# A change to a kernel

A Trainium2 kernel in raw Bass. Each change is traced through the code before it is run; then its result is given, and at the end why.

## The inputs

From the reference program:

~~~python
D_MODEL = 2048
BATCH = 1
SEQ = 256
DEPTH = 2
D_MIX = D_MODEL
D_POOL = D_MIX // 2
POOL_WINDOWS = (2, 4, 8, 16)
N_POOL_GROUPS = len(POOL_WINDOWS)
POOL_C = D_POOL // N_POOL_GROUPS
N_HEADS = 8
NOPE_DIM = 128
ROPE_DIM = 64
V_DIM = 128
D_ATT = N_HEADS * V_DIM
Q_LORA = D_MODEL // 4
KV_LORA = D_MODEL // 4
ROPE_THETA = 10000.0
Q_BLOCK = 128
D_IN = D_POOL + Q_LORA + KV_LORA + ROPE_DIM
D_FF = 5632
CONV_W = 3
PLE_DIM = 256
EPS = 1e-6
kernel_name = 'hybrid_pool_mla_convffn_ple'
_drawn_inputs = setup_inputs
def setup_inputs(seed: int = 0) -> dict:
    key = jax.random.key(seed)
    ks = jax.random.split(key, 24)
    f32 = jnp.float32
    def nrm(k, shape, fan_in):
        return jax.random.normal(k, shape, f32) * (fan_in ** -0.5)
    def gain(k, shape):
        return 1.0 + 0.02 * jax.random.normal(k, shape, f32)
    return {
        'x': jax.random.normal(ks[0], (BATCH, SEQ, D_MODEL), f32),
        'p': jax.random.normal(ks[1], (DEPTH, BATCH, SEQ, PLE_DIM), f32),
        'positions': jnp.broadcast_to(jnp.arange(SEQ, dtype=jnp.int32), (BATCH, SEQ)),
        'norm_mix_g': gain(ks[2], (DEPTH, D_MODEL)),
        'w_in': nrm(ks[3], (DEPTH, D_MODEL, D_IN), D_MODEL),
        'pool_w': nrm(ks[4], (DEPTH, N_POOL_GROUPS, POOL_C, POOL_C), POOL_C),
        'pool_scale': gain(ks[5], (DEPTH, D_POOL)),
        'q_norm_g': gain(ks[6], (DEPTH, Q_LORA)),
        'w_uq': nrm(ks[7], (DEPTH, Q_LORA, N_HEADS * (NOPE_DIM + ROPE_DIM)), Q_LORA),
        'kv_norm_g': gain(ks[8], (DEPTH, KV_LORA)),
        'w_ukv': nrm(ks[9], (DEPTH, KV_LORA, N_HEADS * (NOPE_DIM + V_DIM)), KV_LORA),
        'w_out': nrm(ks[10], (DEPTH, D_MIX, D_MODEL), D_MIX),
        'norm_ffn_g': gain(ks[11], (DEPTH, D_MODEL)),
        'w_up': nrm(ks[12], (DEPTH, D_MODEL, 2 * D_FF), D_MODEL),
        'conv_w': nrm(ks[13], (DEPTH, CONV_W, D_FF), CONV_W),
        'conv_b': 0.01 * jax.random.normal(ks[14], (DEPTH, D_FF), f32),
        'w_down': nrm(ks[15], (DEPTH, D_FF, D_MODEL), D_FF),
        'norm_ple_g': gain(ks[16], (DEPTH, D_MODEL)),
        'w_ple': nrm(ks[17], (DEPTH, PLE_DIM, D_MODEL), PLE_DIM),
        'w_ple_gate': nrm(ks[18], (DEPTH, D_MODEL, D_MODEL), D_MODEL),
        'final_norm_g': gain(ks[19], (D_MODEL,)),
    }
def setup_inputs(seed=0):
    import zlib
    import numpy as np
    out = dict(_drawn_inputs(seed))
    spreads = {}
    factors = {'norm_mix_g': 3.844,
     'pool_scale': 3.944,
     'q_norm_g': 8.0,
     'kv_norm_g': 8.0,
     'norm_ffn_g': 3.499,
     'conv_b': 8.0,
     'norm_ple_g': 8.0,
     'final_norm_g': 2.917}
    for name, (base, spread) in spreads.items():
        noise = np.random.default_rng([zlib.crc32(name.encode()), seed]).standard_normal(out[name].shape)
        drawn = base * np.exp(spread * noise) if base else spread * noise
        out[name] = __import__('jax').numpy.asarray(drawn.astype(out[name].dtype))
    for name, factor in factors.items():
        out[name] = (out[name] * factor).astype(out[name].dtype)
    return out
~~~

## The kernel

This version passes the check below. Parts that the changes do not touch are left out, as marked.

~~~python
from contextlib import ExitStack
import numpy as np
import concourse.bass as bass
from concourse import mybir
P = 128
F32 = mybir.dt.float32
F32R = mybir.dt.float32r
I32 = mybir.dt.int32
ACT = mybir.ActivationFunctionType
ALU = mybir.AluOpType
POOL_WINDOWS = (2, 4, 8, 16)
HEADS, NOPE, ROPE, VDIM = 8, 128, 64, 128
# ... lines 13 to 22 left out
BLK = 512
LATE = (6, 6, 4)
T_BANKS = 4
# ... lines 26 to 31 left out
def layer_plan(d_model, d_ff):
# ... lines 33 to 49 left out
    for name, n in (("mix", kt // 2), ("cq", 2), ("kr", 1), ("ckv", 2), ("diff", 4), ("qrope", 2),
                    ("heads", 3 * HEADS), ("ffn_norm", kt // 2), ("rows", ROWS_JOBS), ("ffn", 4 + JOB_UNIT * (units - 1)),
# ... lines 52 to 71 left out
            last[block[name] + i] = 2 * chunk[name] + m
    for i in range(n_blk):
        last[block["ple"] - n_blk + i] = 2 * (chunk["ple"] - n_blk + i) + 1
    return dict(last=last, n_blk=n_blk, units=units, kt=kt, chunk=chunk, chunks=c, block=block, blocks=b, job=job, jobs=j)
# ... lines 76 to 89 stand in the diff
          w_out, norm_ffn_g, w_up, conv_w, conv_b, w_down, norm_ple_g, w_ple, w_ple_gate, final_norm_g, out):
    L, D, _ = w_in.shape
    S = x.shape[1]
    D_FF = w_down.shape[1]
    D_POOL = pool_scale.shape[1]
# ... lines 95 to 98 left out
    N_BLK, UNITS, KT = plan["n_blk"], plan["units"], plan["kt"]
    CH, BL, JB = plan["chunk"], plan["block"], plan["job"]
    CHUNKS, BLOCKS, JOBS = plan["chunks"], plan["blocks"], plan["jobs"]
    LKT = LORA // P
    PKT = D_POOL // P
# ... lines 104 to 108 left out
    assert 3 * LW <= HALF and sum(LATE) == KT
    assert TT == 2 and LORA == BLK and D_POOL == 2 * BLK and PLE == 2 * P and LKT == 4
    assert CHUNKS % RAW_SLOTS == 0 and 2 * CHUNKS % HALF_SLOTS == 0 and UNIT_CHUNKS % RAW_SLOTS == 0
    assert BLOCKS % 2 == 0 and JOBS % T_BANKS == 0 and JB["ffn"] % T_BANKS == 0 and BL["ffn"] % 2 == 0
    JS, JT, JY = head_jobs(JB["heads"])
# ... lines 114 to 116 left out
    TURNS = JOBS - POOL_JOBS - (ROWS_JOBS - 1) - FFN_JOBS - (P_JOBS - 1)
    def turned(l, job):
        n = job
        for name, skipped in (("diff", POOL_JOBS), ("rows", ROWS_JOBS - 1), ("ffn", FFN_JOBS), ("p", P_JOBS - 1)):
            if job > JB[name]:
                n -= skipped
        return TURNS * l + (n + 1)
# ... lines 124 to 126 left out
    TAP = [POOL_S + PKT + t * FKT for t in range(3)]
# ... lines 128 to 131 left out
    ROWS_G = 3 * KT + PKT
    with ExitStack() as ctx:
        def sb(name, shape, dt=F32, scope=ctx):
            return scope.enter_context(nc.sbuf_tensor(name, shape, dt))
        def sem(name):
            return ctx.enter_context(nc.semaphore(name))
# ... lines 138 to 152 left out
        xb = (sb("xb_hi", [P, KT, S], F32R), sb("xb_lo", [P, KT, S], F32R))
# ... lines 154 to 183 left out
        with ExitStack() as scope:
# ... lines 185 to 192 left out
                qr_tmp = sb("qr_tmp", [P, 2, BLK // 2], scope=early)
            v = (sb("v_hi", [P, TT, HEADS * VDIM], F32R, scope=scope),
                 sb("v_lo", [P, TT, HEADS * VDIM], F32R, scope=scope))
            q_both = sb("q_both", [P, HEADS // 2, 2, S], F32R, scope=scope)
            with ExitStack() as early:
                u_pool = [sb(f"u_pool{i}", [P, 4, PAD + S], scope=early) for i in range(2)]
            prob = sb("prob", [P, 2, 3 * P], scope=scope)
            pt = (sb("pt_hi", [P, 3 * P], F32R, scope=scope), sb("pt_lo", [P, 3 * P], F32R, scope=scope))
        with ExitStack() as scope:
            gate_f = sb("gate_f", [P, 4, S], scope=scope)
            up_f = sb("up_f", [P, 4, S], scope=scope)
            conv = sb("conv", [P, 4, S], scope=scope)
            rstd_row = sb("rstd_row", [P, S], scope=scope)
            sb("below_p", [P, 3, S], scope=scope)
            gt = (sb("gt_hi", [P, 4, S], F32R, scope=scope), sb("gt_lo", [P, 4, S], F32R, scope=scope))
# ... lines 208 to 213 left out
        acc = [ctx.enter_context(nc.psum_tensor(f"acc{i}", [P, 2, BLK], F32)) for i in range(2)]
        tps = ctx.enter_context(nc.psum_tensor("tps", [P, T_BANKS, BLK], F32))
# ... lines 216 to 228 left out
        t_ready = sem("t_ready")
        t_done = sem("t_done")
# ... lines 231 to 262 left out
        qk_hi = sem("qk_hi")
        v_hi = sem("v_hi")
        ypool_hi = sem("ypool_hi")
        s_ready = sem("s_ready")
        e_done = sem("e_done")
        p_rec = sem("p_rec")
        p_norm = sem("p_norm")
        s_sum = sem("s_sum")
        pt_hi = sem("pt_hi")
        y_hi = sem("y_hi")
        rows_wide = sem("rows_wide")
        rows_done = sem("rows_done")
        gate_step = sem("gate_step")
        up_done = sem("up_done")
# ... lines 277 to 296 left out
        Q_T, K_T = 0, HEADS
# ... lines 298 to 321 left out
        def _(sp):
# ... lines 323 to 344 left out
            def load_rows():
# ... lines 346 to 348 left out
                sp.dma_start(rows_g[POOL_S:POOL_S + PKT], pool_scale.rearrange("l (k p) -> k l p", p=P)).then_inc(
# ... lines 350 to 355 left out
            def heads_cols(w, l, width, k0, nk, c0, n):
                view = w.rearrange("l (p k) (h c) -> l p (k h) c", k=LKT, c=width)
                return view[bass.ds(l, 1), :, HEADS * k0:HEADS * (k0 + nk), c0:c0 + n].rearrange(
# ... lines 359 to 440 left out
        def _(pool):
# ... lines 442 to 473 left out
            def factor(done, src, dst, n_terms, step0, halved=False):
                k = 0
                pool.wait_ge(rstd_done, done + 1)
                if src.shape[-1] == N_BLK and len(src.shape) == 3:
                    pool.tensor_tensor(part[:, :, :], src[:, :, 0:2], src[:, :, 2:4], ALU.add).then_inc(rstd_step, 1)
                    pool.wait_ge(rstd_step, step0 + 1)
                    pool.tensor_tensor(mean[:, :], part[:, :, 0], part[:, :, 1], ALU.add).then_inc(rstd_step, 1)
# ... lines 481 to 484 left out
                pool.tensor_tensor(mean[:, :], mean[:, :], consts[:, C_EPS, :], ALU.add).then_inc(rstd_step, 1)
# ... lines 486 to 536 left out
        def _(act):
            copy = nc.scalar.activation
# ... lines 539 to 541 left out
            def split(l, m):
# ... lines 543 to 552 left out
                copy(w_hi[:, half_of(m), 0:n], raw[:, c % RAW_SLOTS, at:at + n], ACT.Copy).then_inc(hi_done, 1)
# ... lines 554 to 558 left out
            def gained(l, job, dst, kt, gain, done):
                act.wait_ge(t_ready, turned(l, job))
# ... lines 561 to 568 left out
            copy(w_hi[:, 0, 0:BLK], raw[:, 0, 0:BLK], ACT.Copy).then_inc(quarter_hi, 1)
# ... lines 570 to 572 left out
            copy(w_hi[:, 0, BLK:HALF], raw[:, 0, BLK:HALF], ACT.Copy).then_inc(hi_done, 1)
# ... lines 574 to 578 left out
            def angles():
                act.wait_ge(dve_setup, DVE_REDUCED)
                copy(sin[:, :, :], red[:, 0], ACT.Sin).then_inc(act_setup, 1)
                copy(cos[:, :, :], red[:, 1], ACT.Sin).then_inc(act_setup, 1)
# ... lines 583 to 594 left out
            def last_tanh(l, t):
# ... lines 596 to 601 left out
                copy(sg[:, 1, t, :], acc[b % 2][:, t, :], ACT.Tanh, scale=rstd["ple"][:, t:t + 1]).then_inc(
                    acc_free[b % 2], 1)
            def whole(l, b, bank, dst, done):
                copy(dst, acc[b % 2][:, bank, :], ACT.Copy).then_inc(done, 1)
            for l in range(L):
# ... lines 607 to 656 left out
                for i in range(2):
                    gained(l, JB["cq"] + i, xb, LAT_Q + 2 * i, G_Q + 2 * i, lat_hi)
# ... lines 659 to 661 left out
                for t in range(TT):
                    copy(lat[:, 1, t, 0:LW], acc[b % 2][:, t, 0:LW], ACT.Copy,
# ... lines 664 to 669 left out
                act.wait_ge(t_ready, turned(l, JB["kr"]))
                bank = tps[:, JB["kr"] % T_BANKS, 0:S]
                copy(k_hi[:, :], bank, ACT.Copy).then_inc(kr_hi, 1)
                for i in range(2):
                    gained(l, JB["ckv"] + i, xb, LAT_KV + 2 * i, G_KV + 2 * i, lat_hi)
                steps(l, 26, 28)
                def pooled(i):
                    u = u_pool[i][:, :, PAD:PAD + S]
                    if i == 0:
                        for k in range(2):
                            b = BL["pool"] + k
                            block_ready(act, l, b)
                            copy(u[:, 2 * k:2 * k + 2, :], acc[b % 2][:, :, S:2 * S], ACT.Copy).then_inc(u_lo, 1)
                    else:
                        halves_used(act, l, 2 * CH["pool"] + 15)
                        copy(u[:, 0:3, :], tps[:, 1:4, S:2 * S], ACT.Copy).then_inc(u_lo, 1)
                        copy(u[:, 3, :], tps[:, 0, S:2 * S], ACT.Copy).then_inc(u_lo, 1)
                def diffs(i, k):
                    act.wait_ge(diff_done, 4 * l + 2 * i + k + 1)
                    kt = DIFF + 4 * i + 2 * k
                    copy(xb[0][:, kt:kt + 2, :], u_pool[i][:, 2 * k:2 * k + 2, PAD:PAD + S], ACT.Copy).then_inc(
# ... lines 691 to 698 left out
                def qk(b, kt, number=None):
# ... lines 700 to 703 left out
                    for k in range(2):
                        copy(xa[0][:, kt + 2 * k:kt + 2 * k + 2, :], acc[b % 2][:, k, :].rearrange(
                            "p (a b) -> p a b", b=S), ACT.Copy).then_inc(qk_hi, 1)
# ... lines 707 to 713 left out
                for i in range(2):
                    job = JB["qrope"] + i
                    act.wait_ge(t_ready, turned(l, job))
                    pair = tps[:, job % T_BANKS, :].rearrange("p (a b) -> p a b", b=S)
                    copy(q_both[0:ROPE, 2 * i:2 * i + 2, 0, :], pair[0:ROPE], ACT.Copy)
                    copy(q_both[ROPE:P, 2 * i:2 * i + 2, 1, :], pair[ROPE:P], ACT.Copy).then_inc(qr_hi, 1)
# ... lines 720 to 733 left out
                def pool_rows(n):
                    b = BL["poolw"] + n
                    block_ready(act, l, b)
                    for k in range(4):
                        kt = 4 * n + k
                        copy(xb[0][:, kt, :], acc[b % 2][:, k // 2, (k % 2) * S:(k % 2 + 1) * S], ACT.Copy,
                             scale=scalar_of(POOL_S + kt)).then_inc(ypool_hi, 1)
                for i in range(HEADS + 2):
                    if i == 0:
# ... lines 743 to 754 stand in the diff
                             scale=SCALE, accum_out=psums[:, i % 2, 0:1])
                        copy(prob[:, i % 2, P:3 * P], prob[:, i % 2, P:3 * P], ACT.Exp, bias=nmx[:, i % 2, 1:2],
                             scale=SCALE, accum_out=psums[:, i % 2, 1:2]).then_inc(e_done, 1)
                    if i == 1:
                        pool_rows(1)
                        steps(l, 50, 51)
                    elif 1 < i <= HEADS:
                        steps(l, 49 + i, 50 + i)
                def norm_job(job0, i, dst, gain):
                    gained(l, job0 + i, dst, 2 * i, gain + 2 * i, hT_hi)
# ... lines 765 to 779 left out
                def split_u(l, v, m):
# ... lines 781 to 785 left out
                    copy(w_hi[:, half_of(m), :], raw[:, c % RAW_SLOTS, (m % 2) * HALF:(m % 2 + 1) * HALF],
                         ACT.Copy).then_inc(hi_done, 1)
                def unit(l, u, v, with_down):
# ... lines 789 to 793 left out
                    if with_down:
# ... lines 795 to 797 left out
                        copy(gt[0][:, :, :], conv[:, :, :], ACT.Copy).then_inc(g_hi, 1)
                    go(2, 9)
                    for k in range(2):
                        block_ready(act, l, b0 + k, v)
                        copy(gate_f[:, 2 * k:2 * k + 2, :], acc[k][:, :, S:2 * S], ACT.Copy).then_inc(gate_lo, 1)
                    go(9, 13)
                    act.wait_ge(conv_done, UNITS * l + u + 1)
                    copy(gate_f[:, :, :], conv[:, :, :], ACT.Tanh, scale=0.5).then_inc(tanh_done, 1)
# ... lines 806 to 808 left out
                    copy(up_f[:, :, :], tps[:, :, S:2 * S], ACT.Copy).then_inc(up_lo, 1)
# ... lines 810 to 815 left out
                copy(xa[0][:, 0:4, :], conv[:, :, :], ACT.Copy).then_inc(g_hi, 1)
                d0 = 2 * (CHUNKS - plan["n_blk"] * 4 - 2 - N_BLK)
                def ple_job(j):
                    for i in (2 * j, 2 * j + 1):
                        norm_job(JB["ple_norm"], i, xb, G_PLE)
                steps(l, d0, d0 + 1)
                act.wait_ge(t_ready, turned(l, JB["p"]))
                copy(ppt[0][:, :, :].rearrange("p a b -> p (a b)"), tps[:, JB["p"] % T_BANKS, :], ACT.Copy).then_inc(
# ... lines 824 to 826 left out
                def pw_out(i):
                    for k in range(2):
# ... lines 829 to 833 left out
                        for t in range(TT):
                            copy(pw[:, i, t, k * BLK:(k + 1) * BLK], acc[b % 2][:, t, :], ACT.Copy).then_inc(
                                acc_free[b % 2], 1)
                def gate_tanh(j):
# ... lines 838 to 844 left out
                    for t in range(TT):
                        if j == N_BLK - 1:
                            last_tanh(l, t)
                        else:
                            copy(sg[:, j % 2, t, :], acc[b % 2][:, t, :], ACT.Tanh,
# ... lines 850 to 878 left out
            def last_square(t):
                act.wait_ge(sq_done, TT * (3 * N_BLK * L + SQ) + t + 1)
                copy(sq_h[:, t, :], h[:, t, SQ * BLK:D], ACT.Square, accum_out=sumsq[:, t, SQ:SQ + 1]).then_inc(
                    sq_done, 1)
            def scale_rows(t):
                act.wait_ge(rstd_done, 5 * L + 2 + t)
                act.wait_ge(fin_gained, 2)
                copy(h_g[:, t, 0:2 * BLK], h_g[:, t, 0:2 * BLK], ACT.Copy, scale=rstd["final"][:, t:t + 1]).then_inc(
# ... lines 887 to 899 left out
        def _(dve):
# ... lines 901 to 910 left out
            dve.sem_inc(t_done, T_BANKS)
# ... lines 912 to 934 left out
            def lo(dst, src, hi, gain=None):
                if gain is None:
                    return dve.tensor_tensor(dst, src, hi.bitcast(F32), ALU.subtract)
                return dve.scalar_tensor_tensor(dst, src, gain, hi.bitcast(F32), ALU.mult, ALU.subtract)
            def gained(l, job, dst, kt, gain, hi_sem, value):
# ... lines 940 to 943 left out
                ins.then_inc(t_done, 1)
# ... lines 945 to 954 left out
            def angles():
# ... lines 956 to 971 left out
                parts = [6.28125]
# ... lines 973 to 992 left out
            for l in range(L):
# ... lines 994 to 1035 left out
                dve.tensor_tensor(o2, o2, kr_tmp[:, 1], ALU.add).then_inc(kr_step, 1)
# ... lines 1037 to 1046 left out
                bank = tps[:, JB["kr"] % T_BANKS, 0:S]
                dve.tensor_copy(mix_row[:, :], tps[:, JB["kr"] % T_BANKS, S:2 * S]).then_inc(win_step, 1)
                lo(k_lo[0:ROPE, 0, :], bank[0:ROPE], k_hi[0:ROPE, :])
                lo(k_lo[ROPE:P, 1, :], bank[ROPE:P], k_hi[ROPE:P, :]).then_inc(t_done, 1)
# ... lines 1051 to 1059 left out
                def pooled(i):
                    u = u_pool[i][:, :, PAD:PAD + S]
                    dve.memset(u_pool[i][:, :, 0:PAD], 0.0)
                    for k in range(2):
                        dve.wait_ge(u_lo, 4 * l + 2 * i + k + 1)
                        if i == 0:
                            tiles, bank = slice(2 * k, 2 * k + 2), acc[(BL["pool"] + k) % 2][:, :, 0:S]
                        elif k == 0:
                            tiles, bank = slice(0, 3), tps[:, 1:4, 0:S]
                        else:
                            tiles, bank = slice(3, 4), tps[:, 0:1, 0:S]
# ... lines 1071 to 1074 left out
                    if i == 1:
                        dve.sem_inc(t_done, POOL_JOBS)
# ... lines 1077 to 1080 left out
                def windows(i, k):
# ... lines 1082 to 1086 left out
                    while shift < w:
                        to = win[:, flip]
                        win_ready()
                        win_next(dve.tensor_tensor(to[:, :, PAD:PAD + S], src[:, :, PAD:PAD + S],
                                                   src[:, :, PAD - shift:PAD + S - shift], ALU.add))
# ... lines 1092 to 1100 left out
                def diffs(i, k):
                    dve.wait_ge(diff_hi, 4 * l + 2 * i + k + 1)
                    kt = DIFF + 4 * i + 2 * k
                    lo(xb[1][:, kt:kt + 2, :], u_pool[i][:, 2 * k:2 * k + 2, PAD:PAD + S],
                       xb[0][:, kt:kt + 2, :]).then_inc(diff_lo, 1)
# ... lines 1106 to 1119 left out
                for t in range(TT):
# ... lines 1121 to 1123 left out
                    ct, st = (z[:, t, :].unsqueeze(1).broadcast_to([P, HEADS, half]) for z in (cos, sin))
# ... lines 1125 to 1133 left out
                    dve.tensor_tensor(o2, o2, tmp[1], ALU.add).then_inc(qr_step, 1)
                    dve.wait_ge(qr_step, 3 * TT * l + 3 * t + 3)
                steps(l, 38, 40)
                def qk(b, kt, number):
                    for k in range(2):
                        dve.wait_ge(qk_hi, 8 * l + number + k + 1)
                        two = lambda x: x[:, kt + 2 * k:kt + 2 * k + 2, :].rearrange("p a b -> p (a b)")
                        lo(xa[1][:, kt + 2 * k:kt + 2 * k + 2, :], acc[b % 2][:, k, :].rearrange(
# ... lines 1142 to 1153 left out
                assert n_win[0] == WIN_STEPS * (l + 1)
                for i in range(2):
# ... lines 1156 to 1158 left out
                    pair = tps[:, job % T_BANKS, :].rearrange("p (a b) -> p a b", b=S)
                    heads = q_both[:, 2 * i:2 * i + 2, :, :]
                    lo(heads[ROPE:P, :, 0, :], pair[0:ROPE], heads[0:ROPE, :, 0, :])
                    lo(heads[0:ROPE, :, 1, :], pair[ROPE:P], heads[ROPE:P, :, 1, :]).then_inc(t_done, 1)
                def value(i):
                    b = BL["v"] + i
                    for t in range(TT):
                        dve.wait_ge(v_hi, 4 * l + 2 * i + t + 1)
                        lo(v[1][:, t, i * BLK:(i + 1) * BLK], acc[b % 2][:, t, :],
# ... lines 1168 to 1174 left out
                def pool_rows(n):
                    b = BL["poolw"] + n
                    for i in range(4):
                        kt = 4 * n + i
                        if i % 2 == 0:
                            dve.wait_ge(ypool_hi, PKT * l + kt + 2)
                        ins = lo(xb[1][:, kt, :], acc[b % 2][:, i // 2, (i % 2) * S:(i % 2 + 1) * S],
                                 xb[0][:, kt, :], scalar_of(POOL_S + kt))
                        if i % 2:
# ... lines 1184 to 1189 stand in the diff
                        dve.sem_inc(scores_seen, 1)
                        dve.tensor_tensor(prob[:, k, 0:P], bank[:, P:2 * P], mask[:, P:2 * P], ALU.add).then_inc(
                            s_sum, 1)
                        dve.tensor_tensor_reduce(prob[:, k, P:3 * P], bank[:, 2 * P:4 * P], mask[:, :], 1.0, MASKED,
                                                 ALU.add, ALU.max, mx[:, k, 1:2])
                        dve.wait_ge(s_sum, HEADS * l + i + 1)
                        dve.tensor_tensor_reduce(prob[:, k, 0:P], bank[:, 0:P], prob[:, k, 0:P], 1.0, MASKED,
                                                 ALU.add, ALU.max, mx[:, k, 0:1]).then_inc(t_done, 1)
                        dve.wait_ge(t_done, JOBS * l + JS[i] + 1 + T_BANKS)
                        dve.tensor_scalar(nmx[:, k, :], mx[:, k, :], -SCALE, None, ALU.mult).then_inc(s_ready, 1)
                    if i == 0:
                        steps(l, 48, 49)
                        pool_rows(0)
                    if i == HEADS + 1:
                        steps(l, 49 + i, 50 + i)
                    if i >= 2:
# ... lines 1206 to 1214 stand in the diff
                        dve.wait_ge(p_rec, HEADS * l + i + 1)
                        dve.tensor_scalar(prob[:, k, 0:P], prob[:, k, 0:P], prec[:, k, 0:1], None, ALU.mult)
                        dve.tensor_scalar(prob[:, k, P:3 * P], prob[:, k, P:3 * P], prec[:, k, 1:2], None,
                                          ALU.mult).then_inc(p_norm, 1)
                    if i == 0:
                        steps(l, 49, 50)
                    elif i == 1:
                        pool_rows(1)
                        steps(l, 50, 51)
                    elif i <= HEADS:
                        steps(l, 49 + i, 50 + i)
                def add_block(l, b, j, v, finished):
                    block_ready(dve, l, b, v)
                    for t in range(TT):
                        hb = h[:, t, j * BLK:(j + 1) * BLK]
                        dve.tensor_tensor(hb, acc[b % 2][:, t, :], hb, ALU.add).then_inc(acc_free[b % 2], 1)
# ... lines 1231 to 1252 left out
                def unit(l, u, vv, with_down):
# ... lines 1254 to 1261 left out
                    def rows_spread():
                        dve.wait_ge(rstd_done, 5 * l + 5)
                        for t in range(TT):
                            ins = dve.tensor_scalar(up_f[:, t, 0:P], ident[:, :], 0.0, rstd["ffn"][:, t:t + 1],
                                                    ALU.mult, ALU.add)
                        ins.then_inc(rows_wide, 1)
                    def rows_kept():
                        dve.wait_ge(t_ready, turned(l, JB["rows"]))
                        dve.tensor_copy(rstd_row[:, :], tps[:, JB["rows"] % T_BANKS, 0:S]).then_inc(t_done, ROWS_JOBS)
                        dve.wait_ge(t_done, JOBS * l + (JB["ffn"] + T_BANKS))
# ... lines 1272 to 1274 left out
                    if with_down:
                        go(0, 2)
                        dve.wait_ge(g_hi, UNITS * l + u)
                        lo(gt[1][:, :, :], conv[:, :, :], gt[0][:, :, :]).then_inc(g_lo, 1)
# ... lines 1279 to 1286 left out
                    for k in range(2):
                        dve.wait_ge(gate_lo, 2 * UNITS * l + 2 * u + (k + 1))
                        dve.tensor_tensor(gate_f[:, 2 * k:2 * k + 2, :], acc[k][:, :, 0:S], gate_f[:, 2 * k:2 * k + 2, :],
                                          ALU.add).then_inc(gate_step, 1)
# ... lines 1291 to 1296 left out
                    for ft in range(4):
                        dve.tensor_scalar(conv[:, ft, :], gate_f[:, ft, :], tap(2, ft),
                                          prm[:, bass.ds(4 * u + (BIAS + ft), 1)], ALU.mult,
                                          ALU.add).then_inc(conv_step, 1)
                    go(11, 12)
                    for ft in range(4):
                        dve.wait_ge(conv_step, c0 + (ft + 1))
                        dve.scalar_tensor_tensor(conv[:, ft, 1:S], gate_f[:, ft, 0:S - 1], tap(1, ft), conv[:, ft, 1:S],
                                                 ALU.mult, ALU.add).then_inc(conv_step, 1)
# ... lines 1306 to 1318 left out
                    def gated():
                        dve.wait_ge(up_lo, UNITS * l + u + 1)
                        dve.tensor_tensor(up_f[:, :, :], tps[:, :, 0:S], up_f[:, :, :], ALU.add).then_inc(up_done, 1)
                        dve.wait_ge(up_done, UNITS * l + u + 1)
                        dve.sem_inc(t_done, 4)
# ... lines 1324 to 1326 left out
                    def add_down(j):
# ... lines 1328 to 1331 left out
                        for t in range(TT):
                            hb = h[:, t, j * BLK:(j + 1) * BLK]
                            dve.tensor_tensor(hb, tps[:, 2 * (j - 2) + t, :], hb, ALU.add).then_inc(t_done, 1)
# ... lines 1335 to 1359 left out
                lo(two(ppt[1]), tps[:, JB["p"] % T_BANKS, :], two(ppt[0])).then_inc(t_done, P_JOBS)
# ... lines 1361 to 1369 left out
                def mean_of(t):
                    dve.wait_ge(sq_done, TT * (3 * N_BLK * L + SQ + 1) + t + 1)
                    dve.wait_ge(rstd_step, STEPS * L + 4)
                    dve.scalar_tensor_tensor(mean[:, t:t + 1], sumsq[:, t, SQ:SQ + 1], 1.0 / D, part[:, t:t + 1, 1],
                                             ALU.mult, ALU.add).then_inc(fin_step, 1)
# ... lines 1375 to 1441 left out
        def _(pe):
# ... lines 1443 to 1450 left out
            def three(dst, a_hi, a_lo, b_hi, b_lo, first, last):
                pe.matmul(dst, a_hi, b_hi, start=first, stop=False)
                pe.matmul(dst, a_lo, b_hi, start=False, stop=False)
                return pe.matmul(dst, a_hi, b_lo, start=False, stop=last)
# ... lines 1455 to 1464 left out
            def square_half(l, m, b, x, kt, first, last, v=None):
                hi, lo = halves(l, m, v)
# ... lines 1467 to 1478 left out
            def new_job(l, job, v=None):
                pe.wait_ge(t_done, JOBS * l + (job + 1) if v is None else JOBS * l + JOB_UNIT * v + (job + 1))
                return tps[:, job % T_BANKS]
            def jobs_split(l, job):
                pe.wait_ge(t_done, JOBS * l + (job + 1 + T_BANKS))
# ... lines 1484 to 1488 left out
            def turn(l, job, tiles, v=None):
                bank = new_job(l, job, v)
# ... lines 1491 to 1493 left out
                ins.then_inc(t_ready, 1)
# ... lines 1495 to 1508 left out
            def front_half(k):
                hi, lo = w_hi[:, half_of(k), :], w_lo[:, half_of(k), :]
# ... lines 1511 to 1542 left out
            for l in range(L):
# ... lines 1544 to 1562 left out
                def late_half(i, blk):
                    hi, lo = halves(l, 2 * CH["ckr"] + 6 * blk + i)
# ... lines 1565 to 1589 left out
                def by_rows(m, bank, a, z, v=None, cautious=0):
# ... lines 1591 to 1600 left out
                    def half(i, ns):
                        lo = w_lo[:, half_of(m + i), :]
# ... lines 1603 to 1653 left out
                def right_bank(n, first):
                    assert JB["diff"] % T_BANKS == 1
                    return new_job(l, JB["diff"] + n) if first else tps[:, (JB["diff"] + n) % T_BANKS]
                by_rows(m, left_bank, 0, 6, None, 2)
                pe.wait_ge(kr_step, 3 * l + 3)
                bank = new_job(l, JB["kr"])
                for t in range(TT):
                    pe.transpose(bank[:, t * P:(t + 1) * P], kr_tok[:, t, :], ident[:, :])
                for t in range(TT):
                    ins = pe.transpose(bank[:, S + t * P:S + (t + 1) * P], u_pool[1][:, t, PAD:PAD + P], ident[:, :])
                ins.then_inc(t_ready, 1)
# ... lines 1665 to 1668 left out
                jobs_split(l, JB["cq"] + 1)
                free_acc(l, b)
                for i in range(2):
                    hi, lo = halves(l, m + i)
                    for k in range(2):
                        cols = slice(k * BLK, (k + 1) * BLK)
                        for t in range(TT):
                            tok = slice(t * P, (t + 1) * P)
                            kt = 2 * i + k
                            ins = three(acc[b % 2][:, t, :], xb[0][:, LAT_Q + kt, tok], xb[1][:, LAT_Q + kt, tok],
                                        hi[:, cols], lo[:, cols], kt == 0, kt == LKT - 1)
                    ins.then_inc(w_used, 1)
                def by_feature(m, b, lat_t):
                    parts = []
                    for n in range(2):
                        free_acc(l, b + n)
                        for k in range(LKT):
                            if n == 0:
                                parts.append(halves(l, m + k))
                            hi, lo = parts[k]
                            for i in range(2):
                                for bank in range(2):
                                    dst = acc[(b + n) % 2][:, bank, i * S:(i + 1) * S]
                                    hd = 4 * n + 2 * bank + i
                                    cols = slice(hd * NOPE, (hd + 1) * NOPE)
                                    ins = three(dst, hi[:, cols], lo[:, cols], xb[0][:, lat_t + k, :],
                                                xb[1][:, lat_t + k, :], k == 0 and i == 0, k == LKT - 1 and i == 1)
# ... lines 1696 to 1701 left out
                jobs_split(l, JB["ckv"] + 1)
# ... lines 1703 to 1708 left out
                parts = []
                for n in range(2):
                    free_acc(l, b + n)
                    for k in range(LKT):
                        if n == 0:
                            parts.append(halves(l, m + k))
                        hi, lo = parts[k]
                        cols = slice(n * BLK, (n + 1) * BLK)
                        for t in range(TT):
                            tok = slice(t * P, (t + 1) * P)
                            ins = three(acc[(b + n) % 2][:, t, :], xb[0][:, LAT_KV + k, tok],
                                        xb[1][:, LAT_KV + k, tok], hi[:, cols], lo[:, cols], k == 0, k == LKT - 1)
# ... lines 1721 to 1724 left out
                def scores(i):
                    bank = new_job(l, JS[i]) if i > 0 else tps[:, JS[0] % T_BANKS]
                    q_hi, q_lo = xa[0][:, Q_T + i, 0:P], xa[1][:, Q_T + i, 0:P]
                    parts = bank[:, 0:2 * P].rearrange("p (a b) -> p a b", b=P)
                    pe.matmul(parts, q_hi, x_both[:, K_T + i, :, 0:P], start=True, stop=False)
                    pe.matmul(bank[:, 0:P], q_lo, xa[0][:, K_T + i, 0:P], start=False, stop=False)
                    odd = i % 2
                    pe.matmul(parts, q_both[:, i // 2, odd, 0:P], k_all[:, 0:2 + odd:1 + odd, 0:P], start=False,
                              stop=True)
                    dst = bank[:, 2 * P:4 * P]
                    three(dst, xa[0][:, Q_T + i, P:S], xa[1][:, Q_T + i, P:S], xa[0][:, K_T + i, :],
                          xa[1][:, K_T + i, :], True, False)
                    pe.matmul(dst, q_both[:, i // 2, odd, P:S], k_hi[:, :], start=False, stop=False)
# ... lines 1738 to 1745 stand in the diff
                    three(bank[:, P:S], v[0][:, 1, f], v[1][:, 1, f], pt[0][:, S:3 * P], pt[1][:, S:3 * P],
                          False, True).then_inc(t_ready, 1)
                def probs(i):
                    pe.wait_ge(p_norm, HEADS * l + i + 1)
                    bank = new_job(l, JT[i])
                    for n in range(3):
                        ins = pe.transpose(bank[:, n * P:(n + 1) * P], prob[:, i % 2, n * P:(n + 1) * P],
                                           ident[:, :])
                    ins.then_inc(t_ready, 1)
                def pool_out(i):
                    b = BL["poolw"] + i
                    hi, lo = halves(l, 2 * CH["poolw"] + i)
                    free_acc(l, b)
                    for g in range(2):
                        for n in range(2):
                            dst = acc[b % 2][:, g, n * S:(n + 1) * S]
                            for k in range(2):
                                cols = slice((2 * g + k) * S + n * P, (2 * g + k) * S + (n + 1) * P)
                                d = DIFF + 4 * i + 2 * g + k
                                ins = three(dst, hi[:, cols], lo[:, cols], xb[0][:, d, :], xb[1][:, d, :], k == 0,
                                            k == 1)
                    ins.then_inc(w_used, 1)
# ... lines 1768 to 1779 stand in the diff
                        pool_out(1)
                    elif i <= HEADS:
                        j, k = (i - 1) // 4, (i - 1) % 4
                        if j == 0 and k == 2:
                            block_split(l, BL["poolw"] + 1)
                        square_half(l, m_out + i - 1, b_out + j, xb, 2 * k, k == 0, False)
                m_out += HEADS
                for j in range(2):
                    for k in range(4):
                        if j == 0 and k in (0, 3):
                            jobs_split(l, JY[HEADS - 3 if k == 0 else HEADS - 1])
                        square_half(l, m_out, b_out + j, xb, 8 + 2 * k, False, k == 3)
                        m_out += 1
                        if j == 0 and k == 0:
                            outputs(HEADS - 1)
                        if j == 1 and k == 1:
                            pe.wait_ge(h_ready, 3 * N_BLK * l + N_BLK + 1)
                            turn_h(l, JB["ffn_norm"], 0)
                            turn_h(l, JB["ffn_norm"], 1)
                square_halves(l, m_out, b_out + 2, xb, 0, 2)
# ... lines 1800 to 1802 left out
                square_halves(l, m_out, b_out + 2, xb, 2, 8)
                m_out += 8
                square_halves(l, m_out, b_out + 3, xb, 0, 2)
# ... lines 1806 to 1808 left out
                square_halves(l, m_out, b_out + 3, xb, 2, 8)
                def down(m, b, g, v=None, job=None):
                    for i in range(2):
                        hi, lo = halves(l, m + i, v)
                        if i == 0 and job is None:
                            free_acc(l, b, v)
                        for k in range(2):
                            cols = slice(k * BLK, (k + 1) * BLK)
                            for t in range(TT):
# ... lines 1818 to 1821 left out
                                elif ft == 0:
                                    dst = new_job(l, job + t, v)
                                else:
                                    dst = tps[:, (job + t) % T_BANKS]
                                ins = three(dst, g[0][:, ft, tok], g[1][:, ft, tok], hi[:, cols],
                                            lo[:, cols], ft == 0, ft == 3)
                        ins.then_inc(w_used, 1)
                        yield i
                def unit(u, v, with_down):
# ... lines 1831 to 1837 left out
                    def up_bank(n, first):
                        return new_job(l, j0 + n, v) if first else tps[:, n]
                    if with_down:
                        by_rows(m0, gate_bank, 0, 8, v)
                    else:
# ... lines 1843 to 1848 left out
                        bank = new_job(l, JB["rows"])
                        for t in range(TT):
                            ins = pe.transpose(bank[:, t * P:(t + 1) * P], up_f[:, t, 0:P], ident[:, :])
                        ins.then_inc(t_ready, 1)
                        jobs_split(l, JB["ffn_norm"] + 7)
# ... lines 1854 to 1861 left out
                jobs_split(l, JB["ffn_norm"] + 5)
# ... lines 1863 to 1867 left out
                for j in range(N_BLK):
                    for i in down(m + 2 * j, b + j, xa):
# ... lines 1870 to 1872 left out
                        elif i == 0:
# ... lines 1874 to 1876 left out
                def last_rows(m, b, i0):
                    for t in range(TT):
                        tok = slice(t * P, (t + 1) * P)
                        for i in range(i0, KT // 2):
                            hi, lo = halves(l, m + i)
# ... lines 1882 to 1892 left out
                for i in range(2):
                    parts = [halves(l, m), None]
                    for n in range(2):
                        free_acc(l, b + n)
                        cols = slice(n * BLK, (n + 1) * BLK)
                        for k in range(2):
                            if n == 0 and k == 1:
                                parts[1] = halves(l, m + 1)
                            hi, lo = parts[k]
# ... lines 1902 to 1946 left out
~~~

## The check

Each version is built for the chip and then run in the instruction-level simulator with its race detector on. The run must end, and the outputs must be finite and agree with the reference within bounds. A version can fail by a data race, a semaphore race, a deadlock, NaN or inf, wrong values, a read of memory that it has not written, or a refusal by the build. The simulator fills memory that was never written with NaN and refuses most reads of bytes that still belong to an earlier tile. The race detector takes semaphore waits and drains, with what follows from them, as order. Queue order serves between TensorE's matmuls and transposes, except in the row-tile case below; on another engine it does not order a compute instruction's write after an earlier compute instruction's read, whatever the distance. It also counts as data races, when nothing orders them, two engines on one PSUM bank and 32-partition quadrant, reads included; two matmuls from different row tiles of one tiling mode into one bank and quadrant; and two Pool instructions in which different Q7 cores both read or both write the same 16 partitions, the cores being counted from each operand's start partition. A wait on an engine's compute instruction covers its earlier compute instructions. Most reads of SBUF or PSUM bytes last written under another tensor's name are refused, padding included.

## Change 1, to the kernel above

~~~diff
--- before.py
+++ after.py
@@ -76,14 +76,14 @@
 def head_jobs(first):
     s, t, y, n = {}, {}, {}, first
     for i in range(HEADS + 2):
+        if 1 <= i <= HEADS:
+            t[i - 1] = n
+            n += 1
         if i < HEADS:
             s[i] = n
             n += 1
         if i >= 2:
             y[i - 2] = n
-            n += 1
-        if 1 <= i <= HEADS:
-            t[i - 1] = n
             n += 1
     return s, t, y
 def build(nc, x, p, positions, norm_mix_g, w_in, pool_w, pool_scale, q_norm_g, w_uq, kv_norm_g, w_ukv,
@@ -743,12 +743,12 @@
                         pool_rows(0)
                     if i == HEADS + 1:
                         steps(l, 49 + i, 50 + i)
+                    if 1 <= i <= HEADS:
+                        act.wait_ge(t_ready, turned(l, JT[i - 1]))
+                        copy(pt[0][:, :], tps[:, JT[i - 1] % T_BANKS, 0:3 * P], ACT.Copy).then_inc(pt_hi, 1)
                     if i >= 2:
                         act.wait_ge(t_ready, turned(l, JY[i - 2]))
                         copy(xb[0][:, PKT + i - 2, :], tps[:, JY[i - 2] % T_BANKS, 0:S], ACT.Copy).then_inc(y_hi, 1)
-                    if 1 <= i <= HEADS:
-                        act.wait_ge(t_ready, turned(l, JT[i - 1]))
-                        copy(pt[0][:, :], tps[:, JT[i - 1] % T_BANKS, 0:3 * P], ACT.Copy).then_inc(pt_hi, 1)
                     if i < HEADS:
                         act.wait_ge(s_ready, HEADS * l + i + 1)
                         copy(prob[:, i % 2, 0:P], prob[:, i % 2, 0:P], ACT.Exp, bias=nmx[:, i % 2, 0:1],
@@ -1184,6 +1184,9 @@
                             ins.then_inc(acc_free[b % 2], 1)
                 for i in range(HEADS + 2):
                     k = i % 2
+                    if 1 <= i <= HEADS:
+                        dve.wait_ge(pt_hi, HEADS * l + i)
+                        lo(pt[1][:, :], tps[:, JT[i - 1] % T_BANKS, 0:3 * P], pt[0][:, :]).then_inc(t_done, 1)
                     if i < HEADS:
                         bank = tps[:, JS[i] % T_BANKS]
                         dve.wait_ge(t_ready, turned(l, JS[i]))
@@ -1206,9 +1209,6 @@
                         dve.wait_ge(y_hi, HEADS * l + i - 1)
                         lo(xb[1][:, PKT + i - 2, :], tps[:, JY[i - 2] % T_BANKS, 0:S],
                            xb[0][:, PKT + i - 2, :]).then_inc(t_done, 1)
-                    if 1 <= i <= HEADS:
-                        dve.wait_ge(pt_hi, HEADS * l + i)
-                        lo(pt[1][:, :], tps[:, JT[i - 1] % T_BANKS, 0:3 * P], pt[0][:, :]).then_inc(t_done, 1)
                     if i < HEADS:
                         dve.wait_ge(e_done, HEADS * l + i + 1)
                         dve.reciprocal(prec[:, k, :], psums[:, k, :]).then_inc(p_rec, 1)
@@ -1738,8 +1738,7 @@
                     ins = pe.matmul(dst, q_both[:, i // 2, odd, P:S], k_lo[:, odd, :], start=False, stop=True)
                     ins.then_inc(t_ready, 1)
                 def outputs(i):
-                    assert JT[i] >= JY[i] - T_BANKS
-                    jobs_split(l, JT[i])
+                    jobs_split(l, max(JT[i], JY[i] - T_BANKS))
                     bank = tps[:, JY[i] % T_BANKS]
                     f = slice(i * VDIM, (i + 1) * VDIM)
                     three(bank[:, 0:S], v[0][:, 0, f], v[1][:, 0, f], pt[0][:, 0:S], pt[1][:, 0:S], True, False)
@@ -1768,12 +1767,12 @@
                 jobs_split(l, JB["qrope"] + 1)
                 m_out, b_out = 2 * CH["out"], BL["out"]
                 for i in range(HEADS + 2):
+                    if 1 <= i <= HEADS:
+                        probs(i - 1)
                     if i < HEADS:
                         scores(i)
                     if 2 <= i <= HEADS:
                         outputs(i - 2)
-                    if 1 <= i <= HEADS:
-                        probs(i - 1)
                     if i == 0:
                         pe.wait_ge(diff_lo, 4 * l + 4)
                         pool_out(0)
~~~

### Trace

1. The hunks in diff order.
 - `head_jobs`: each trip now numbers t[i-1], s[i], y[i-2], where it was s, y, t. This changes the `tps` bank of most of these jobs.
 - ACT: the `pt[0]` copy (`pt_hi`) moves ahead of the `xb[0]` y copy (`y_hi`).
 - DVE: the `pt[1]` `lo` (inc `t_done`) moves to the top of the trip.
 - `outputs`: the assert is gone, and the wait is on job max(JT[i], JY[i]-4).
 - PE loop: `probs(i-1)` now precedes `scores(i)` and `outputs(i-2)`.

2. Numbering, relative to JB["heads"].
 - i=0: s0=0.
 - i=1: t0=1, s1=2.
 - i=2: t1=3, s2=4, y0=5.
 - i=3: t2=6, s3=7, y1=8.
 - i=7: t6=18, s7=19, y5=20.
 - i=8: t7=21, y6=22.
 - i=9: y7=23.
 
 There are 24 jobs, matching `3 * HEADS`. PE issues them in this order. `outputs(7)` comes last, after `outputs(6)`, so `t_ready` values from `turned` still name the right jobs. DVE increments `t_done` as t, s, y per trip, the same order. The counts hold.

3. Do the banks recycle safely? `new_job(job)` waits `t_done` for job+1. With the initial `sem_inc(t_done, T_BANKS)`, that means job-4 is split. `outputs(0)` writes bank 5%4=1 relative, last used by t0=1, and `max(1, 1)` waits for t0. `outputs(1)` takes y1=8 with max(3, 4)=4, so s2 is split. `outputs(7)` takes max(21, 19)=21. Every reuse of a bank waits for job-4, and DVE's split of a t or y job itself waits on ACT's copy through `pt_hi` or `y_hi`. PSUM closes.

4. Can the new order hang? On trip 1, `probs(0)` waits for `p_norm` 1. DVE posts it on trip 0 after `e_done`, which ACT gives on trip 0. DVE's `pool_rows(0)` needs `pool_out(0)`, issued on PE's trip 0 before `probs(0)`. On trip 2, `probs(1)` needs `p_norm` 2 from DVE's trip 1. That needs s1, issued after t0 on PE, and DVE's t0 split, which needs ACT's copy after t0's transposes. On trip 3, `scores(3)` (job 7) waits for t1 (3) split, which depends only on `probs(1)`. The printed waits form no cycle. The tail waits `jobs_split(l, JY[5])`, job 20, already issued on trip 7, and then `jobs_split(l, JY[7])` after `outputs(7)`. The `steps` bodies are left out, but their places in the trips do not change.

5. Is `prob[:, i % 2]` overwritten too early? DVE's trip 2 writes slot 0 for head 2 while `probs(0)` was its reader. DVE passed `dve.wait_ge(pt_hi, HEADS * l + i)` on trip 1, and that copy followed `t_ready` of t0. It closes.

6. Is `pt` overwritten too early? `pt` is one pair of `[P, 3 * P]` tensors with no slot index, so successive heads share the same bytes. `outputs(i-2)` reads `pt[0][:, 0:S]`, `pt[1][:, 0:S]` and the `S:3 * P` parts. Trip 2:
 - PE issues `probs(1)` (its transposes inc `t_ready` for job 3), then `scores(2)`, then `outputs(0)`, which must read head 0's `pt`.
 - ACT on trip 2 first runs `act.wait_ge(t_ready, turned(l, JT[1]))`, then `copy(pt[0][:, :], ...)` with head 1's probabilities. That wait covers PE instructions up to `probs(1)`; `outputs(0)` is later in the queue.
 - PE's only wait ahead of those reads is for t0 split (and job 0 for `scores(2)`). It neither makes ACT wait nor follows the new copy.
 
 So ACT's write of `pt[0]` and PE's read of it have no order. Before the diff, `outputs(0)` preceded `probs(1)` on PE and ACT also waited for the y job first, so `t_ready` covered the read. Both orders are gone.

7. Does any other wait hold ACT back? Between trip 1's copy and trip 2's, ACT waits for `s_ready` of head 1 and block 1 of `poolw`. These come from DVE's s1 and PE's `pool_out(1)`, both before `outputs(0)`. A left-out `steps` wait would have to depend on `outputs(0)`, but trip 1's steps run before PE can reach it, since PE's trip 2 begins only with `probs(1)` and the second `square_half` comes after `outputs(0)`. None closes it.

8. `pt[1]` is the same. DVE's trip 2 waits for `pt_hi` 2 only, then writes `pt[1]`, while `outputs(0)` may still be reading or not have begun. A middle trip, i=5, repeats this: head 4 is written to `pt` against `outputs(3)`. Head 7 on trip 8 meets `outputs(6)`. The last, `outputs(7)`, has no successor in the layer.

9. In timing, `scores(2)` stands between `probs(1)` and `outputs(0)`, so head 1's probabilities could well be used with head 0's values. Finite wrong values are a consequence, behind the race. The PSUM banks, job counts and waits hold. The forecast is a data race in SBUF: ACT's write of `pt[0]` (and DVE's of `pt[1]`) against the matmuls of `outputs(0)` in layer 0, trip 2, on every schedule.

Verdict before the run: it fails with a data race (chance of passing: 2 in 100).

### Result

The version failed with a data race.

~~~text
RaceCondition: Single-core race (core 0)
WRITE(pt_hi) without proper synchronization with prior op READ(pt_hi) which is PE instruction #986, but this WRITE is only synchronized with PE instructions through #976.
Prior Instruction I-6484 :  PE Matmult out=[dt.float32@tps_set:[[2048, 128], [1, 256]]] in=[dt.float32r@pt_hi_set:[[384, 128], [1, 256]], dt.float32r@v_lo_set:[[2048, 128], [1, 128]]] start_tensor_calc=False stop_tensor_calc=False tile_size=(128, 128) tile_position=(0, 0) 
Current Instruction I-1263 : ACT Activation wait:S[t_ready]>=19 out=[dt.float32r@pt_hi_set:[[384, 128], [1, 384]]] in=[dt.float32@tps_set+1024:[[2048, 128], [1, 384]], 0, 1, 0] func=ActivationFunctionType.Copy  update:S[pt_hi]++1
~~~

## Trying a fix

Step 6 found this fault. I-1263, ACT's `pt_hi` copy, waits for `t_ready` 19 and so covers PE through #976; I-6484, #986, still reads `pt_hi` beside `v_lo` in `outputs`. The copy must wait for the y job; `pt_hi` then orders `pt[1]` too.

~~~diff
--- before.py
+++ after.py
@@ -745,5 +745,5 @@
                         steps(l, 49 + i, 50 + i)
                     if 1 <= i <= HEADS:
-                        act.wait_ge(t_ready, turned(l, JT[i - 1]))
+                        act.wait_ge(t_ready, turned(l, JY[i - 2] if i > 1 else JT[0]))
                         copy(pt[0][:, :], tps[:, JT[i - 1] % T_BANKS, 0:3 * P], ACT.Copy).then_inc(pt_hi, 1)
                     if i >= 2:
~~~

From trip 2 on, the copy follows `outputs(i-2)`, whose job number exceeds that of `probs(i-1)`, so one count covers both. DVE's `pt[1]` write follows through `pt_hi`. The new risk is a cycle: in trip 5, `probs(4)`, `scores(5)` and `outputs(3)` need only jobs 8, 9 and 10 split, all on DVE's trips 3 and 4. No cycle appears; left-out `steps` waits or a hidden second race remain a small risk. Chance of passing: 90 in 100.

The patched version passed the check.

The run confirms the cure: no race on `pt` and no deadlock; the patched version was not run on a chip. The patched version gives up copying head i-1's `pt` during `outputs(i-2)`. DVE's scores split already stood behind that copy in change 1; from trip 2 on it now stands behind `outputs(i-2)` as well. "need only jobs 8, 9 and 10 split" is false: `probs(4)` also waits for `p_norm`, which DVE's trip 4 posts. The left-out `steps` caused no deadlock here.

## Why change 1 failed

The deciding rule is the check's: a wait on an engine's compute instruction covers that engine's earlier compute instructions; by itself it covers none of the later ones. Before the change, either of two things sufficed: PE issued `outputs(i - 2)` ahead of `probs(i - 1)`, and ACT waited for the y job ahead of its `pt` copy. A chip is exposed too, since the Trainium skill's page "Trainium Architecture — The Big Picture" says that engines run independently and that unsynchronised concurrent access to the same memory is a real hazard.

The trace in hindsight. Step 6 decided it and named both lost orders. The patched version restores one, ACT's wait for the y job, and keeps `probs` first on PE.

Step 6 says "PE's only wait ahead of those reads", which is false: `probs(1)` first waits for `p_norm` and for its own bank. Neither wait orders the copy and the read.

Step 4 says that the split of t1 "depends only on `probs(1)`", which is false: DVE also waits for `pt_hi`, so for ACT's copy.

Step 7 gives a reason that the printed lines do not bear out: "trip 1's steps run before PE can reach it". ACT increments `e_done` before `pool_rows(1)` and `steps(l, 50, 51)`, and DVE increments `p_norm` before its own, so neither count holds PE back until those steps are over. Whether the `square_half` of trip 1 does so rests on left-out lines, as do the bodies of `steps`. The message settles that they do not order the pair it reports.

The job numbers of step 2 and the waits that steps 3 and 5 name recount correctly. The DVE race of step 8 follows from the code, but no message showed it; the patched version orders that write through `pt_hi`. The wrong values of step 9 were not shown by a run.

To carry over. When a change reorders a producer's jobs around a single-slot buffer shared by successive items, check that the waits ahead of each overwrite, directly or through other engines, cover the last read of the previous item. Where the read is a compute instruction's, a wait on it or on a later compute instruction of the same engine serves, and so does one that the overwriting engine made earlier.
